# A change to a kernel

A Trainium2 kernel in raw Bass. Each change is traced through the code before it is run; then its result is given, and at the end why.

## The inputs

From the reference program:

~~~python
D_MODEL = 2048
BATCH = 1
SEQ = 256
DEPTH = 1
GRID_W = 64
CTX_LEN = 256
HA = 8
DK_A = 128
DV_A = 128
WK_A = HA * DK_A
WA = HA * DV_A
CHUNK_A = 64
POOL_WINDOWS = (2, 4, 8, 16)
N_POOL = 4
POOL_GW = 256
WB = N_POOL * POOL_GW
HQ = 8
HKV = 2
GQ = HQ // HKV
HD = 128
WC = HQ * HD
WINDOW = 128
BLOCK_Q = 128
ROPE_THETA = 10000.0
N_BRANCH = 3
BRANCH_W = 1024
D_FF = 4 * D_MODEL
N_ADA = 6
LN_EPS = 1e-5
RMS_EPS = 1e-6
ALPHA = (2.0 * DEPTH) ** 0.25
BETA = (8.0 * DEPTH) ** -0.25
COL_AQ = 0
COL_AI = COL_AQ + WK_A
COL_AG = COL_AI + WA
COL_AFF = COL_AG + WA
COL_AFB = COL_AFF + WK_A
COL_B = COL_AFB + WK_A
COL_CQ = COL_B + WB
COL_CK = COL_CQ + WC
COL_CV = COL_CK + HKV * HD
COL_GATE = COL_CV + HKV * HD
N_COLS = COL_GATE + N_BRANCH * D_MODEL
kernel_name = 'hybrid_dit_hgrn2_pool_swa_trunk'
_drawn_inputs = setup_inputs
def setup_inputs(seed: int = 0) -> dict:
    key = jax.random.key(seed)
    ks = jax.random.split(key, 20)
    def nrm(k, shape, s):
        return jax.random.normal(k, shape, jnp.float32) * s
    return {
        'x': nrm(ks[0], (BATCH, SEQ, D_MODEL), 1.0),
        'c': nrm(ks[1], (BATCH, D_MODEL), 1.0),
        'ctx': nrm(ks[2], (BATCH, CTX_LEN, D_MODEL), 1.0),
        'c_ctx': nrm(ks[3], (D_MODEL,), 1.0),
        'w_ada': nrm(ks[4], (DEPTH, D_MODEL, N_ADA * D_MODEL), 0.3 * D_MODEL ** -0.5),
        'b_ada': nrm(ks[5], (DEPTH, N_ADA * D_MODEL), 0.02),
        'w_in': nrm(ks[6], (DEPTH, D_MODEL, N_COLS), D_MODEL ** -0.5),
        'hgrn_lb': nrm(ks[7], (DEPTH, 2, WK_A), 0.1),
        'hgrn_norm': 1.0 + nrm(ks[8], (DEPTH, WA), 0.1),
        'pool_w': nrm(ks[9], (DEPTH, N_POOL, POOL_GW, POOL_GW), POOL_GW ** -0.5),
        'pool_scale': 1.0 + nrm(ks[10], (DEPTH, WB), 0.1),
        'attn_sink': nrm(ks[11], (DEPTH, HQ), 0.5),
        'w_branch': nrm(ks[12], (DEPTH, N_BRANCH, BRANCH_W, D_MODEL), BRANCH_W ** -0.5),
        'w_out': nrm(ks[13], (DEPTH, D_MODEL, D_MODEL), BETA * D_MODEL ** -0.5),
        'ln1_g': 1.0 + nrm(ks[14], (DEPTH, D_MODEL), 0.1),
        'ln1_b': nrm(ks[15], (DEPTH, D_MODEL), 0.02),
        'w_ff1': nrm(ks[16], (DEPTH, D_MODEL, D_FF), D_MODEL ** -0.5),
        'w_ff2': nrm(ks[17], (DEPTH, D_FF, D_MODEL), BETA * D_FF ** -0.5),
        'ln2_g': 1.0 + nrm(ks[18], (DEPTH, D_MODEL), 0.1),
        'ln2_b': nrm(ks[19], (DEPTH, D_MODEL), 0.02),
    }
def setup_inputs(seed=0):
    import zlib
    import numpy as np
    out = dict(_drawn_inputs(seed))
    spreads = {}
    factors = {'ctx': 8.0,
     'c_ctx': 8.0,
     'b_ada': 3.76,
     'hgrn_norm': 23.758,
     'pool_scale': 8.0,
     'attn_sink': 8.0,
     'ln1_b': 2.745,
     'ln2_b': 2.931}
    for name, (base, spread) in spreads.items():
        noise = np.random.default_rng([zlib.crc32(name.encode()), seed]).standard_normal(out[name].shape)
        drawn = base * np.exp(spread * noise) if base else spread * noise
        out[name] = jnp.asarray(drawn.astype(out[name].dtype))
    for name, factor in factors.items():
        out[name] = (out[name] * factor).astype(out[name].dtype)
    return out
~~~

## The kernel

This version passes the check below. Parts that the changes do not touch are left out, as marked.

~~~python
from contextlib import ExitStack
import numpy as np
import concourse.bass as bass
from concourse import mybir
F32 = mybir.dt.float32
F32R = mybir.dt.float32r
U8 = mybir.dt.uint8
ALU = mybir.AluOpType
ACT = mybir.ActivationFunctionType
AX = mybir.AxisListType.X
P = 128
D = 2048
T = 256
C = 256
KT = D // P
PW = 512
CK = 4
HEADS = 8
HD = 128
GRID_W = 64
ALPHA = 2.0 ** 0.25
# ... lines 22 to 27 left out
PAN_AQ, PAN_AI, PAN_AG, PAN_AF, PAN_B, PAN_CQ, PAN_CKV, PAN_GATE = 0, 2, 4, 6, 10, 12, 14, 15
V_C, V_CC, V_BADA, V_NORM, V_PSC, V_L1G, V_L1B, V_L2G, V_L2B, V_SINK, NV = (
    0, 16, 32, 128, 136, 144, 160, 176, 192, 208, 216)
K_ID, K_TRI, K_COS, K_SIN, K_SEL, NK = 0, 128, 384, 640, 896, 898
PAIRED = "sa" * 4
GATED = ("sa" * 4 + "ss") * 2
# ... lines 34 to 44 stand in the diff
class Phase:
    former = None
    def __init__(self, name, n, body, panels, before):
        self.name, self.n, self.body, self.panels = name, n, body, panels
        (self.r0, self.c0, self.a0, self.g0, self.u0, self.f0) = before
        self.at = [l for l, kind in enumerate(body) if kind == "s"] + [len(body)]
# ... lines 51 to 87 left out
    out, before, former = {}, (0, 0, 0, 0, 0, {"A": 0, "V": 0}), None
# ... lines 89 to 91 left out
        before, former = out[name].after(), panels[-1][2]
    return out
PH = phases()
KINDS = "".join(body * n for _, n, body, _ in PHASES)
def reuse_needs(ph, its, local):
    split, sums = [], []
    for it in its:
        before = KINDS[:max(0, ph.r0 + it * len(ph.body) + local - 3)]
# ... lines 100 to 103 left out
def build(nc, vecs, cst, rcnt, masks, xT, w_ada, w_in, pool_w, w_br, w_out, w_f1, w_f2, outT):
    with ExitStack() as ctx:
        KB = 1024
# ... lines 107 to 109 left out
        def at(name, shape, off, dt=F32):
            return nc.alloc_sbuf_tensor_at(name, shape, dt, offset=base + int(off))
# ... lines 112 to 114 left out
        hL = at("hL", [P, KT, 2, T], 64 * KB, F32R)
        acc = at("acc", [P, KT, T], 64 * KB)
# ... lines 117 to 124 left out
        ax = at("ax", [P, KT, T], 96 * KB)
        res = at("res", [P, KT, T], 112 * KB)
        xin = at("xin", [P, KT, 2, T], 128 * KB)
        kk = at("kk", [P, 2 * HEADS, T], 128 * KB)
        lf = at("lf", [P, 2 * HEADS, T], 144 * KB)
        mT = at("mT", [P, KT, T], 128 * KB)
        yR = [at("yR0", [P, HEADS, 2, T], 144 * KB, F32R), at("yR1", [P, HEADS, 2, T], 168 * KB, F32R)]
        h2 = at("h2", [P, KT, 2, T], 128 * KB, F32R)
        vl = at("vl", [P, 2, HEADS * HD], 160 * KB)
        vc = at("vc", [P, 2, HEADS * HD], 168 * KB)
# ... lines 135 to 143 left out
        z4 = at("z4", [P, 4, C + T], 192 * KB)
        kc = at("kc", [P, 4, C], 200 * KB)
        kcT = at("kcT", [P, 4 * C], 204 * KB)
        zLs = [at("zL0", [P, C + T], 208 * KB), at("zL1", [P, C + T], 212 * KB)]
        zm = at("zm", [P, C + T], 214 * KB)
# ... lines 149 to 154 left out
        gz = at("gz", [P, 2, T], 192 * KB)
        pin = at("pin", [P, 2, 272], 160 * KB)
# ... lines 157 to 164 stand in the diff
        asum = at("asum", [P, PW], 210 * KB)
        sg = at("sg", [P, 4, T], 212 * KB)
        mu = at("mu", [P, T], 208 * KB)
        rstd = at("rstd", [P, T], 209 * KB)
        cs = at("cs", [P, NK], 216 * KB)
        vv = at("vv", [P, NV], 216 * KB + 3616)
        mk = at("mk", [P, 7, P], 216 * KB + 4480, U8)
        sm = at("sm", [P, 2, KT], 216 * KB + 5376)
        mods1 = at("mods1", [P, 2 * KT, 2], 216 * KB + 5504)
        mods2 = at("mods2", [P, 4 * KT], 216 * KB + 5760)
        col = at("col", [P, 2, 8], 216 * KB + 6080)
        ones = at("ones", [P, P], 222 * KB)
        main = ctx.enter_context(nc.psum_tensor("main", [P, 4, 512], F32))
        side = ctx.enter_context(nc.psum_tensor("side", [P, 4, 512], F32))
        ADA_PS = 448
        def sem(name):
            return ctx.enter_context(nc.semaphore(name))
        raw_full = [sem(f"raw_full{i}") for i in range(4)]
        hi_made, lo_made, ada_used = sem("hi_made"), sem("lo_made"), sem("ada_used")
        released = {"w_used": sem("w_used"), "blk_done": sem("blk_done")}
        w_used, blk_done = released["w_used"], released["blk_done"]
        freed = {"A": sem("freed_by_act"), "V": sem("freed_by_dve")}
        (cst_in, x_in, pool_ld, ax_ld, stored, silu_sig, silu_in, silu_hi, silu_lo, mods_ps, h_tmp, h_hi, h_lo,
# ... lines 188 to 201 stand in the diff
                eng.sem_inc(passed, 1)
        def head_blocks(t, g, h):
# ... lines 204 to 209 stand in the diff
        @block.sync
        def _(sp):
            def load(name, it, local, src, its=None):
                ph = PH[name]
                split, sums, former = reuse_needs(ph, its or (it,), local)
                slot, _ = ph.raw(0, local)
                first = its[0] if its else it
                if "s" in former and first * ph.ns + split > 0:
                    wait(sp, lo_made, it * ph.ns + split)
                if "a" in former:
                    wait(sp, ada_used, it * ph.na + sums)
                sp.dma_start(raw[:, slot].rearrange("p a b -> p (a b)"), src).then_inc(raw_full[slot], 16)
            for n in range(32):
# ... lines 223 to 253 stand in the diff
            with sp.Fori(0, 4) as f:
                for half, w in enumerate((w_f1, w_f2)):
# ... lines 256 to 259 left out
        def _(act):
            A = nc.scalar.activation
            drain = nc.scalar.drain
            def split(name, it, s):
                ph = PH[name]
                slot, full = ph.raw(it, ph.at[s])
                wait(act, raw_full[slot], full)
                if name != "ada" or s >= 2:
                    which, count = ph.released(it, s)
                    wait(act, released[which], count)
                nc.scalar.copy(whi[:, ph.parity(s)], raw[:, slot]).then_inc(hi_made, 1)
            def blk(name, it, panel, b):
                wait(act, blk_done, PH[name].blocks_before(it, panel) + (b + 1))
# ... lines 273 to 288 left out
            for t in range(3):
# ... lines 290 to 296 left out
                for b in range(4):
                    blk("vals", 0, t, b)
                    if t < 2:
                        dst = (vc, vl)[b // 2][:, b % 2, PW * t:PW * (t + 1)]
                    elif b < 2:
                        dst = ak[:, b]
                    else:
                        dst = av[:, 2 * (b - 2):2 * (b - 1)].rearrange("p a n -> p (a n)")
                    nc.scalar.copy(dst, main[:, b]).then_inc(freed["A"], 1)
            def key_copy(it):
                wait(act, key_tr, it + 1)
                nc.scalar.copy(kcT[:], side[:, 0:2].rearrange("p a b -> p (a b)")).then_inc(key_cp, 1)
# ... lines 309 to 349 stand in the diff
                        nc.scalar.copy(q_t[:, b], main[:, b, 0:T]).then_inc(freed["A"], 1)
                if k == 5:
# ... lines 352 to 367 left out
            for i in range(2):
                for k in range(12):
# ... lines 370 to 384 left out
                    if k % 4 == 3 and k < 8:
                        for b in range(4):
                            blk("mix", i, k // 4, b)
                            if k == 3:
                                A(ya[:, i * 4 + b], main[:, b, 0:T], ACT.Sigmoid).then_inc(gs_sig, 1)
                            else:
                                nc.scalar.copy(cq[:, i * 4 + b], main[:, b, 0:T]).then_inc(freed["A"], 1)
# ... lines 392 to 405 stand in the diff
                    if h == 0 and k == 0:
# ... lines 407 to 434 left out
            for b in range(8):
                wait(act, pool_ps, b // 2 * 2 + 2 if b < 6 else b + 1)
                A(xb[:, b], side[:, (b % 7) // 2, (b % 7) % 2 * T:(b % 7) % 2 * T + T], ACT.Identity,
                  scale=vv[:, V_PSC + b:V_PSC + b + 1]).then_inc(pool_y, 1)
            act.dma_start(ax[:], xT.rearrange("p (k v t) -> p k v t", v=2, t=T)[:, :, 1]).then_inc(ax_ld, 16)
            with act.Fori(0, 2) as h:
                def residual(k):
                    if k == 5:
                        wait(act, ax_ld, 16)
                        nc.scalar.mul(ax[:, bass.ts(h, 8)], ax[:, bass.ts(h, 8)], ALPHA).then_inc(ax_in, 1)
                gates(2, h, residual)
            with act.Fori(0, 4) as i:
# ... lines 447 to 452 stand in the diff
                    wait(act, cen_done, 4 * n + q + 1)
                    A(sqb[:, 4 * q:4 * q + 4], res[:, 4 * q:4 * q + 4], ACT.Square).then_inc(sq_done, 1)
                wait(act, var_ps, n + 1)
                A(rstd[:], side[:, 1, 0:T], ACT.Ln, scale=1.0 / D, bias=LN_EPS)
# ... lines 457 to 466 stand in the diff
                        split("mlp", f * 8 + i, k + 1)
                with act.Fori(0, 3) as i:
                    for k in range(4):
                        split("mlp", f * 8 + i + 4, k + 1)
                for k in range(3 if last else 4):
                    split("mlp", f * 8 + 7, k + 1)
            with act.Fori(0, 3) as f:
# ... lines 474 to 481 stand in the diff
        def _(pool):
# ... lines 483 to 485 left out
            TT = nc.gpsimd.tensor_tensor
            drain = nc.gpsimd.drain
            def two_parts(out, src, count):
                one = ones[:, 0:1] if len(src.shape) == 2 else ones[:, 0:1].unsqueeze(2)
# ... lines 490 to 505 left out
            for i in range(2):
                for k in range(8):
# ... lines 508 to 510 left out
                        pool.wait_ge((o_ps, y_done)[k], i)
# ... lines 512 to 518 stand in the diff
                                      st[:, bass.ts(i + 2, 4)].rearrange("p e d -> p (e d)")).then_inc(vg_in, 1)
# ... lines 520 to 570 left out
            with pool.Fori(0, 2) as h:
                for p in range(2):
                    rows = bass.ds(h * 8 + 4 * p, 4)
# ... lines 574 to 579 stand in the diff
                    for b in range(4):
                        drain()
                        wait(pool, freed["V"], f * 32 + i * 4 + (PH["mlp"].f0["V"] + b + 1))
# ... lines 583 to 586 left out
        def _(dve):
            TT, TS, STT = nc.vector.tensor_tensor, nc.vector.tensor_scalar, nc.vector.scalar_tensor_tensor
            drain = nc.vector.drain
            def split(name, it, s):
                ph = PH[name]
                dve.wait_ge(hi_made, ph.split_count(it, s))
                slot, par = ph.raw(0, ph.at[s])[0], ph.parity(s)
                TT(wlo[:, par], raw[:, slot], whi[:, par].bitcast(F32), ALU.subtract).then_inc(lo_made, 1)
            def blk(name, it, panel, b):
                dve.wait_ge(blk_done, PH[name].blocks_before(it, panel) + (b + 1))
            def ada_sum(name, it, local, n, k):
                slot, full = PH[name].raw(it, local)
                wait(dve, raw_full[slot], full)
                if k == 0:
                    dve.wait_ge(asum_ps, n + 1)
                for j in range(CK):
                    s = sm[:, 0, k * CK + j:k * CK + j + 1]
                    if k == 0 and j == 0:
                        last = TS(asum[:], raw[:, slot, j], s, None, ALU.mult)
                    else:
                        drain()
                        last = STT(asum[:], raw[:, slot, j], s, asum[:], ALU.mult, ALU.add)
                last.then_inc(ada_used, 1)
# ... lines 610 to 640 left out
            for s in range(1, 13):
# ... lines 642 to 693 stand in the diff
                q4 = q_t[:, bass.ts(i, 4)]
# ... lines 695 to 718 left out
            def outputs(i):
# ... lines 720 to 723 left out
                for e in range(4):
                    last = STT(ya[:, i * 4 + e], lv[1][:, 1, e], vv[:, i * 4 + (V_NORM + e):i * 4 + (V_NORM + e + 1)],
                               ya[:, i * 4 + e], ALU.mult, ALU.mult)
                last.then_inc(y_done, 1)
# ... lines 728 to 733 stand in the diff
                        level_scores(i, k - 2)
# ... lines 735 to 741 left out
                    if k == 3:
                        for b in range(4):
                            blk("mix", i, 0, b)
                            dve.wait_ge(gs_sig, i * 4 + (b + 1))
                            TT(ya[:, i * 4 + b], ya[:, i * 4 + b], main[:, b, 0:T],
                               ALU.mult).then_inc(freed["V"], 1)
                    if k == 11:
                        for b in range(4):
# ... lines 750 to 773 stand in the diff
                                if j == 2:
                                    last.then_inc(m_done, 1)
# ... lines 776 to 800 left out
            with dve.Fori(0, 2) as h:
                gates(1, h, lambda k: None)
            with dve.Fori(0, 2) as h:
# ... lines 804 to 812 stand in the diff
                for k in range(4):
                    split("out", i, k + 1)
                for b in range(4):
                    blk("out", i, 0, b)
# ... lines 817 to 823 stand in the diff
                    TT(r4, r4, mu[:].unsqueeze(1).to_broadcast([P, 4, T]), ALU.subtract).then_inc(cen_done, 1)
                dve.wait_ge(rstd_in, n + 1)
# ... lines 826 to 851 stand in the diff
                        split("mlp", f * 8 + i, k + 1)
                    for b in range(4):
                        dve.wait_ge(hid_lo, f * 16 + i * 4 + (b + 1))
                        blk("mlp", f * 8 + i, 0, b)
                        nc.vector.tensor_scalar_max(sqb[:, b], main[:, b, 0:T], 0.0).then_inc(freed["V"], 1)
                def second(i, n):
# ... lines 858 to 871 left out
            for k in range(KT):
# ... lines 873 to 883 stand in the diff
            def bank(name, it, panel, b):
                ph = PH[name]
# ... lines 886 to 895 left out
            def panel(name, it, n, first, x, with_ctx=False, ready=None, between=lambda k: None):
                chunks = PH[name].panels[n][0]
                for k in range(chunks):
                    par = weights(name, it, first + k)
                    if ready is not None:
                        ready(k)
                    for b in range(4):
                        if k == 0:
                            bank(name, it, n, b)
                        for j in range(CK):
                            kt = k * CK + j
                            w_hi, w_lo = (w[:, par, j, P * b:P * (b + 1)] for w in (whi, wlo))
                            start, stop = kt == 0, kt == chunks * CK - 1
                            if with_ctx:
                                mm(main[:, b, 0:C], w_hi, hC[:, kt, 0], start=start, stop=False)
                                mm(main[:, b, 0:C], w_hi, hC[:, kt, 1], start=False, stop=False)
                                mm(main[:, b, 0:C], w_lo, hC[:, kt, 0], start=False, stop=stop)
                                last = three(main[:, b, C:], w_hi, w_lo, hL[:, kt, 0], hL[:, kt, 1],
                                             False, stop, skip=True)
                            else:
                                last = three(main[:, b, 0:T], w_hi, w_lo, x[:, kt, 0], x[:, kt, 1], start, stop)
                        if k == chunks - 1:
                            last.then_inc(blk_done, 1)
                    if k < chunks - 1:
                        last.then_inc(w_used, 1)
                    between(k)
# ... lines 922 to 928 left out
            for t in range(8):
# ... lines 930 to 939 left out
                last.then_inc(blk_done, 1)
# ... lines 941 to 946 stand in the diff
                for k in range(4):
                    par = weights("vals", 0, 4 * t + k)
                    inputs_ready(k)
                    for b in range(4):
# ... lines 951 to 953 left out
                        for j in range(CK):
# ... lines 955 to 957 left out
                            last = mm(main[:, b], x[:, kt, 1, tile], whi[:, par, j], start=False, stop=kt == KT - 1)
                        if k == 3:
# ... lines 960 to 965 stand in the diff
                    if k == 0:
                        bank("vals", 0, 2, b)
# ... lines 968 to 985 left out
                    if k == 3:
# ... lines 987 to 1023 stand in the diff
                if k:
# ... lines 1025 to 1043 left out
            with pe.Fori(0, 2) as i:
# ... lines 1045 to 1053 left out
                                      start=True, stop=True)
                        last.then_inc(o_ms, 1)
# ... lines 1056 to 1071 stand in the diff
                    u = k
                    if u < 8:
# ... lines 1074 to 1124 left out
            with pe.Fori(0, 4) as i:
                panel("out", i, 0, 0, mR, ready=lambda k: pe.wait_ge(m_lo, k + 1))
                for b in range(4):
                    pe.wait_ge(freed["V"], i * 4 + (PH["out"].f0["V"] + b + 1))
                    sums(0, res[:, i * 4 + b], False, False)
            sums(0, mu[:], False, True).then_inc(mean_ps, 1)
# ... lines 1131 to 1137 stand in the diff
                pe.wait_ge(res_done, k + 1)
                last = sums(0, res[:, k], k == 0, k == KT - 1)
# ... lines 1140 to 1196 left out
~~~

## The check

Each version is built for the chip and then run in the instruction-level simulator with its race detector on. The run must end, and the outputs must be finite and agree with the reference within bounds. A version can fail by a data race, a semaphore race, a deadlock, NaN or inf, wrong values, a read of memory that it has not written, or a refusal by the build. The simulator fills memory that was never written with NaN and refuses most reads of bytes that still belong to an earlier tile.

## Change 1, to the kernel above

~~~diff
--- before.py
+++ after.py
@@ -34,11 +34,12 @@
 BRANCHES = (0, 2, 1)
 PHASES = [
     ("ada", 1, "s" * 32, [(4, 1, "A")] * 8),
-    ("vals", 1, "s" * 12, [(4, 4, "A")] * 3),
+    ("vals", 1, "sa" * 12, [(4, 4, "A")] * 3),
     ("forget", 4, PAIRED, [(4, 4, "A")]),
-    ("query", 1, "s" * 8, [(4, 4, "A"), (4, 4, "V")]),
+    ("query", 1, "sss" + "sa" * 4 + "s", [(4, 4, "A"), (4, 4, "V")]),
     ("mix", 2, "s" * 12, [(4, 4, "V"), (4, 4, "A"), (4, 4, "V")]),
-    ("gates", 6, GATED, [(4, 4, "A"), (2, 4, "V")] * 2),
+    ("gates", 4, GATED, [(4, 4, "A"), (2, 4, "V")] * 2),
+    ("last", 2, "s" * 12, [(4, 4, "A"), (2, 4, "V")] * 2),
     ("out", 4, "ssss", [(4, 4, "V")]),
     ("mlp", 32, "ssss", [(4, 4, "V")]),
 ]
@@ -157,8 +158,7 @@
         win = [at("win0", [P, 2, 272], 160 * KB + 2304), at("win1", [P, 2, 272], 160 * KB + 4608)]
         pd = at("pd", [P, HEADS, T], 200 * KB)
         sqb = at("sqb", [P, KT, T], 192 * KB)
-        x_t = at("x_t", [P, 2, T], 204 * KB)
-        h_t = at("h_t", [P, 2, T], 206 * KB)
+        h4 = at("h4", [P, 4, T], 204 * KB)
         vg = at("vg", [P, 2, PW], 208 * KB)
         sg_st = at("sg_st", [P, 2, PW], 212 * KB)
         avg = at("avg", [P, 4, HD], 208 * KB)
@@ -188,14 +188,14 @@
          am_used, z_log, z_arg, key_in, key_tr, key_cp, st_ps, st_cp, asum_done, asum_ps, lv_arg, lv_exp,
          lv_op, lv_sc, lv_cp, vg_in, o_exp, o_op, o_ps, o_sq, o_ms, o_rs, y_done, gs_sig, at_sw, at_rot, at_v,
          at_sc, at_max, at_exp, at_norm, at_tr, at_cp, at_o, at_y, zero_set, y_lo, sg_in, pool_diff, pool_ps,
-         pool_y, m_done, m_hi, m_lo, ax_in, mean_ps, mu_in, cen_done, sq_done, var_ps, rstd_in, h2_tmp, h2_hi,
-         h2_lo, hid_sq, hid_hi, hid_lo, passed, res_done, y_out, cleared) = (sem(x) for x in (
+         pool_y, m_done, m_lo, ax_in, mean_ps, mu_in, cen_done, sq_done, var_ps, rstd_in, h2_tmp, h2_hi,
+         h2_lo, acc_zero, hid_lo, passed, res_done, y_out, cleared) = (sem(x) for x in (
             "cst_in x_in pool_ld ax_ld stored silu_sig silu_in silu_hi silu_lo mods_ps h_tmp h_hi h_lo "
             "am_used z_log z_arg key_in key_tr key_cp st_ps st_cp asum_done asum_ps lv_arg lv_exp "
             "lv_op lv_sc lv_cp vg_in o_exp o_op o_ps o_sq o_ms o_rs y_done gs_sig at_sw at_rot at_v "
             "at_sc at_max at_exp at_norm at_tr at_cp at_o at_y zero_set y_lo sg_in pool_diff pool_ps "
-            "pool_y m_done m_hi m_lo ax_in mean_ps mu_in cen_done sq_done var_ps rstd_in h2_tmp h2_hi "
-            "h2_lo hid_sq hid_hi hid_lo passed res_done y_out cleared").split())
+            "pool_y m_done m_lo ax_in mean_ps mu_in cen_done sq_done var_ps rstd_in h2_tmp h2_hi "
+            "h2_lo acc_zero hid_lo passed res_done y_out cleared").split())
         def wait(eng, semaphore, value):
             eng.wait_ge(semaphore, value)
             if not isinstance(value, int):
@@ -204,6 +204,8 @@
             return t[:, bass.ts(g, 4)].rearrange("p e (n a h) -> p (e n) a h", a=2, h=h)
         def level_blocks(t, h):
             return t.rearrange("p e (n a h) -> p (e n) a h", a=2, h=h)
+        def branch_phase(j, h):
+            return ("gates", h + 2 * j) if j < 2 else ("last", h)
         def keys_of(unit):
             return slice(384, 512) if unit % 2 == 0 else slice(256, 384)
         block = ctx.enter_context(nc.Block())
@@ -223,31 +225,39 @@
                 load("ada", 0, n, w_ada[n])
             for n, panel in enumerate((PAN_AI, PAN_AI + 1, PAN_CKV)):
                 for k in range(4):
-                    load("vals", 0, 4 * n + k, w_in[4 * panel + k])
+                    load("vals", 0, 8 * n + 2 * k, w_in[4 * panel + k])
+                    load("vals", 0, 8 * n + 2 * k + 1, w_ada[32 + 4 * n + k])
             def forget(i, its):
                 for k in range(4):
                     load("forget", i, 2 * k, w_in[i * 4 + (4 * PAN_AF + k)], its)
-                    load("forget", i, 2 * k + 1, w_ada[i * 4 + (32 + k)], its)
+                    load("forget", i, 2 * k + 1, w_ada[i * 4 + (44 + k)], its)
             forget(0, None)
             with sp.Fori(1, 4) as i:
                 forget(i, (1, 2, 3))
+            local = 0
             for n in range(8):
-                load("query", 0, n, w_in[4 * PAN_AQ + n])
+                load("query", 0, local, w_in[4 * PAN_AQ + n])
+                local += 1
+                if 3 <= n < 7:
+                    load("query", 0, local, w_ada[60 + n - 3])
+                    local += 1
             with sp.Fori(0, 2) as i:
                 for n, panel in enumerate((PAN_AG, PAN_CQ, PAN_B)):
                     for k in range(4):
                         load("mix", i, 4 * n + k, w_in[i * 4 + (4 * panel + k)], (0, 1))
             for j, branch in enumerate(BRANCHES):
-                its = (2 * j, 2 * j + 1)
+                name, step, offset, its = ("gates", 2, 2 * j, (2 * j, 2 * j + 1)) if j < 2 else ("last", 1, 0, (0, 1))
                 with sp.Fori(0, 2) as h:
+                    it = h + offset
                     for p in range(2):
+                        first = 10 * p if j < 2 else 6 * p
                         for k in range(4):
-                            load("gates", h + 2 * j, 10 * p + 2 * k,
+                            load(name, it, first + step * k,
                                  w_in[h * 8 + (4 * (PAN_GATE + 4 * branch + p) + k)], its)
-                            load("gates", h + 2 * j, 10 * p + 2 * k + 1, w_ada[h * 8 + (48 + 16 * j + 4 * p + k)],
-                                 its)
+                            if j < 2:
+                                load(name, it, first + 2 * k + 1, w_ada[h * 8 + (64 + 16 * j + 4 * p + k)], its)
                         for k in range(2):
-                            load("gates", h + 2 * j, 10 * p + 8 + k, w_br[h * 4 + (8 * branch + 2 * p + k)], its)
+                            load(name, it, first + 4 * step + k, w_br[h * 4 + (8 * branch + 2 * p + k)], its)
             with sp.Fori(0, 4) as i:
                 for k in range(4):
                     load("out", i, k, w_out[i * 4 + k], range(4))
@@ -309,41 +319,52 @@
             def state_copy(it):
                 wait(act, st_ps, it + 1)
                 nc.scalar.copy(st[:, bass.ts(it, 4)].rearrange("p a b -> p (a b)"), side[:, 2]).then_inc(st_cp, 1)
-            def gate_pair(it, n):
-                for b in (2 * n, 2 * n + 1):
-                    L = zLs[b % 2]
-                    drain()
-                    A(L[:], z4[:, b], ACT.Abs)
-                    drain()
-                    A(L[:], L[:], ACT.Exp, scale=-1.0)
-                    drain()
-                    A(L[:], L[:], ACT.Ln, bias=1.0).then_inc(z_log, 1)
-                for b in (2 * n, 2 * n + 1):
-                    wait(act, z_arg, it * 4 + (b + 1))
-                    A(kk[:, it * 4 + b], zm[:, C:], ACT.Exp, scale=-1.0)
-                    A(kc[:, b], zLs[b % 2][:, 0:C], ACT.Exp).then_inc(key_in, 1)
+            def gate_log(it, b):
+                L = zLs[b % 2]
+                drain()
+                A(L[:], z4[:, b], ACT.Abs)
+                drain()
+                A(L[:], L[:], ACT.Exp, scale=-1.0)
+                drain()
+                A(L[:], L[:], ACT.Ln, bias=1.0).then_inc(z_log, 1)
+            def gate_keys(it, b):
+                wait(act, z_arg, it * 4 + (b + 1))
+                A(kk[:, it * 4 + b], zm[:, C:], ACT.Exp, scale=-1.0)
+                A(kc[:, b], zLs[b % 2][:, 0:C], ACT.Exp).then_inc(key_in, 1)
             def logits_out(it):
                 drain()
                 for b in range(4):
                     blk("forget", it, 0, b)
                     nc.scalar.copy(z4[:, b], main[:, b]).then_inc(freed["A"], 1)
             nc.scalar.preload_act_table_set("natural_log_exp_and_others")
+            def forget(it, second):
+                for k in range(4):
+                    split("forget", it, k + 1)
+                    if second and k == 0:
+                        key_copy(it - 2)
+                    if second and k == 1:
+                        state_copy(it - 2)
+                    if k:
+                        gate_keys(it - 1, k - 1)
+                    gate_log(it - 1, k)
+                gate_keys(it - 1, 3)
+                logits_out(it)
             for k in range(4):
                 split("forget", 0, k + 1)
             logits_out(0)
-            with act.Fori(1, 4) as i:
-                for k in range(4):
-                    split("forget", i, k + 1)
-                    if k < 2:
-                        gate_pair(i - 1, k)
-                    if k == 3:
-                        key_copy(i - 1)
-                logits_out(i)
-                state_copy(i - 1)
+            forget(1, False)
+            with act.Fori(2, 4) as i:
+                forget(i, True)
             for k in range(8):
                 split("query", 0, k + 1)
-                if k in (0, 2):
-                    gate_pair(3, k // 2)
+                if k == 0:
+                    key_copy(2)
+                if k == 1:
+                    state_copy(2)
+                if 1 <= k < 5:
+                    gate_keys(3, k - 1)
+                if k < 4:
+                    gate_log(3, k)
                 if k == 3:
                     for b in range(4):
                         blk("query", 0, 0, b)
@@ -392,14 +413,14 @@
             wait(act, vg_in, 2)
             swap(0)
             def gates(j, h, between):
-                it = h + 2 * j
+                name, it = branch_phase(j, h)
                 for k in range(12):
-                    split("gates", it, k + 1)
+                    split(name, it, k + 1)
                     between(k)
                     if k in (3, 9):
                         p = k // 6
                         for b in range(4):
-                            blk("gates", it, 2 * p, b)
+                            blk(name, it, 2 * p, b)
                             A(sg[:, b], main[:, b, 0:T], ACT.Sigmoid).then_inc(freed["A"], 1)
             for h in range(2):
                 def attend(k):
@@ -447,6 +468,7 @@
                 for k in range(4):
                     split("out", i, k + 1)
             def norm(n):
+                nc.scalar.preload_act_table_set("natural_log_exp_and_others")
                 wait(act, mean_ps, n + 1)
                 A(mu[:], side[:, 0, 0:T], ACT.Copy, scale=1.0 / D).then_inc(mu_in, 1)
                 for q in range(4):
@@ -457,10 +479,15 @@
                 drain()
                 A(rstd[:], rstd[:], ACT.Exp, scale=-0.5).then_inc(rstd_in, 1)
             norm(0)
-            for k in range(KT):
-                wait(act, h2_tmp, k + 1)
-                nc.scalar.mul(ax[:, k], x_t[:, k % 2], ALPHA)
-                nc.scalar.copy(h2[:, k, 0], h_t[:, k % 2]).then_inc(h2_hi, 1)
+            for q in range(4):
+                wait(act, h2_tmp, q + 1)
+                for k in range(4 * q, 4 * q + 4):
+                    last = A(h2[:, k, 0], res[:, k], ACT.Identity, scale=mods2[:, 2 * KT + k:2 * KT + k + 1],
+                             bias=mods2[:, KT + k:KT + k + 1])
+                last.then_inc(h2_hi, 1)
+                for k in range(4 * q, 4 * q + 4):
+                    A(ax[:, k], res[:, k], ACT.Identity, scale=vv[:, V_L1G + k:V_L1G + k + 1],
+                      bias=vv[:, V_L1B + k:V_L1B + k + 1])
             def mlp(f, last):
                 with act.Fori(0, 4) as i:
                     for k in range(4):
@@ -474,8 +501,8 @@
                 mlp(f, False)
             mlp(3, True)
             norm(1)
-            wait(act, y_out, 4)
             for q in range(4):
+                wait(act, y_out, q + 1)
                 act.dma_start(outT[:, 4 * q:4 * q + 4], acc[:, 4 * q:4 * q + 4]).then_inc(stored, 16)
             wait(act, stored, 64)
         @block.gpsimd
@@ -512,7 +539,7 @@
                     level_args(i, k)
                 drain()
                 if i == 0:
-                    pool.wait_ge(asum_ps, 5)
+                    pool.wait_ge(asum_ps, 9)
                 nc.gpsimd.tensor_copy(vg[:], vl[:, :, bass.ts(i, PW)])
                 nc.gpsimd.tensor_copy(sg_st[:, 0], st[:, bass.ts(i, 4)].rearrange("p e d -> p (e d)"))
                 nc.gpsimd.tensor_copy(sg_st[:, 1],
@@ -574,6 +601,7 @@
                     drain()
                     wait(pool, m_done, h * 8 + (4 * p + 4))
                     two_parts([mR[:, rows, n] for n in range(2)], mT[:, rows], m_lo)
+            nc.gpsimd.memset(acc[:], 0.0).then_inc(acc_zero, 1)
             pool.sem_inc(hid_lo, 4)
             with pool.Fori(0, 4) as f:
                 with pool.Fori(0, 4) as i:
@@ -642,52 +670,52 @@
                 split("vals", 0, s)
                 if s == 1:
                     modulate()
-            def gate_pair(it, n, backward):
-                for b in (2 * n, 2 * n + 1):
-                    L, z = zLs[b % 2], z4[:, b]
-                    drain()
-                    dve.wait_ge(z_log, it * 4 + (b + 1))
-                    if b:
-                        dve.wait_ge(key_in, it * 4 + b)
-                    STT(zm[:], z, 0.0, L[:], ALU.max, ALU.add)
-                    STT(z, z, 0.0, L[:], ALU.min, ALU.subtract)
-                    drain()
-                    one = ones[:, 0:1].to_broadcast([P, C])
-                    dst, lat, ctx_f = lf[:, it * 4 + b], z4[:, b, C:], z4[:, b, 0:C]
-                    if backward:
-                        back = L[:, C:]
-                        nc.vector.tensor_tensor_scan(back[:, ::-1], one, lat[:, ::-1], 0.0, ALU.mult, ALU.add)
-                        nc.vector.memset(L[:, 0:1], 0.0)
-                        nc.vector.tensor_tensor_scan(L[:, 1:C], one[:, 1:], ctx_f[:, 0:C - 1], 0.0,
-                                                     ALU.mult, ALU.add)
-                    else:
-                        nc.vector.tensor_tensor_scan(dst, one, lat, 0.0, ALU.mult, ALU.add)
-                        nc.vector.memset(L[:, C - 1:C], 0.0)
-                        nc.vector.tensor_tensor_scan(L[:, 0:C - 1][:, ::-1], one[:, 1:], ctx_f[:, 1:][:, ::-1], 0.0,
-                                                     ALU.mult, ALU.add)
-                    drain()
-                    if backward:
-                        nc.vector.tensor_copy(dst, back)
-                    TT(L[:, 0:C], L[:, 0:C], zm[:, 0:C], ALU.subtract).then_inc(z_arg, 1)
+                ada_sum("vals", 0, 2 * s - 1, (s - 1) // 4, (s - 1) % 4)
+            def gate_block(it, b, backward):
+                L, z = zLs[b % 2], z4[:, b]
+                drain()
+                dve.wait_ge(z_log, it * 4 + (b + 1))
+                if b:
+                    dve.wait_ge(key_in, it * 4 + b)
+                STT(zm[:], z, 0.0, L[:], ALU.max, ALU.add)
+                STT(z, z, 0.0, L[:], ALU.min, ALU.subtract)
+                drain()
+                one = ones[:, 0:1].to_broadcast([P, C])
+                dst, lat, ctx_f = lf[:, it * 4 + b], z4[:, b, C:], z4[:, b, 0:C]
+                if backward:
+                    back = L[:, C:]
+                    nc.vector.tensor_tensor_scan(back[:, ::-1], one, lat[:, ::-1], 0.0, ALU.mult, ALU.add)
+                    nc.vector.memset(L[:, 0:1], 0.0)
+                    nc.vector.tensor_tensor_scan(L[:, 1:C], one[:, 1:], ctx_f[:, 0:C - 1], 0.0,
+                                                 ALU.mult, ALU.add)
+                else:
+                    nc.vector.tensor_tensor_scan(dst, one, lat, 0.0, ALU.mult, ALU.add)
+                    nc.vector.memset(L[:, C - 1:C], 0.0)
+                    nc.vector.tensor_tensor_scan(L[:, 0:C - 1][:, ::-1], one[:, 1:], ctx_f[:, 1:][:, ::-1], 0.0,
+                                                 ALU.mult, ALU.add)
+                drain()
+                if backward:
+                    nc.vector.tensor_copy(dst, back)
+                TT(L[:, 0:C], L[:, 0:C], zm[:, 0:C], ALU.subtract).then_inc(z_arg, 1)
             def forget(it, backward):
                 for k in range(4):
                     split("forget", it, k + 1)
-                    ada_sum("forget", it, 2 * k + 1, it, k)
-                    if k < 2 and backward is not None:
-                        gate_pair(it - 1, k, backward)
+                    ada_sum("forget", it, 2 * k + 1, it + 3, k)
+                    if backward is not None:
+                        gate_block(it - 1, k, backward)
             forget(0, None)
             with dve.Fori(1, 3) as i:
                 forget(i, False)
             forget(3, True)
             for k in range(8):
                 split("query", 0, k + 1)
-                if k in (0, 2):
-                    gate_pair(3, k // 2, True)
+                if k < 4:
+                    gate_block(3, k, True)
+                if 3 <= k < 7:
+                    ada_sum("query", 0, 4 + 2 * (k - 3), 7, k - 3)
             for b in range(4):
                 blk("query", 0, 1, b)
                 nc.vector.tensor_copy(q_t[:, 4 + b], main[:, b, 0:T]).then_inc(freed["V"], 1)
-            dve.wait_ge(asum_ps, 5)
-            TT(mods2[:, 0:KT], side[:, 3, ADA_PS:ADA_PS + KT], vv[:, V_BADA + 32:V_BADA + 48], ALU.add)
             def level_operands(i, k):
                 h = LEVELS[k]
                 t = lv[k % 2]
@@ -728,6 +756,10 @@
             for i in range(2):
                 for k in range(12):
                     split("mix", i, k + 1)
+                    if i == k == 0:
+                        dve.wait_ge(asum_ps, 9)
+                        TT(mods2[:, 0:2 * KT], side[:, 3, ADA_PS:ADA_PS + 2 * KT], vv[:, V_BADA + 32:V_BADA + 64],
+                           ALU.add)
                     if i and k == 0:
                         outputs(0)
                     if 2 <= k < 11:
@@ -750,24 +782,24 @@
                             blk("mix", i, 2, b)
                             nc.vector.tensor_copy(xb[:, i * 4 + b], main[:, b, 0:T]).then_inc(freed["V"], 1)
             def gates(j, h, between):
-                it = h + 2 * j
+                name, it = branch_phase(j, h)
                 for k in range(12):
-                    split("gates", it, k + 1)
+                    split(name, it, k + 1)
                     p, q = k // 6, k % 6
-                    if q < 4:
-                        ada_sum("gates", it, 10 * p + 2 * q + 1, h * 2 + (4 + 4 * j + p), q)
+                    if q < 4 and j < 2:
+                        ada_sum("gates", it, 10 * p + 2 * q + 1, h * 2 + (8 + 4 * j + p), q)
                     between(k)
                     if q == 5:
                         for b in range(4):
-                            blk("gates", it, 2 * p + 1, b)
+                            blk(name, it, 2 * p + 1, b)
                             dst = mT[:, h * 8 + (4 * p + b)]
                             if j == 0:
-                                dve.wait_ge(freed["A"], it * 8 + (PH["gates"].f0["A"] + 4 * p + b + 1))
+                                dve.wait_ge(freed["A"], it * 8 + (PH[name].f0["A"] + 4 * p + b + 1))
                                 TT(dst, sg[:, b], main[:, b, 0:T], ALU.mult).then_inc(freed["V"], 1)
                             else:
                                 dve.sem_inc(passed, 1)
                                 drain()
-                                dve.wait_ge(freed["A"], it * 8 + (PH["gates"].f0["A"] + 4 * p + b + 1))
+                                dve.wait_ge(freed["A"], it * 8 + (PH[name].f0["A"] + 4 * p + b + 1))
                                 TT(gz[:, b % 2], sg[:, b], main[:, b, 0:T], ALU.mult).then_inc(freed["V"], 1)
                                 drain()
                                 last = TT(dst, dst, gz[:, b % 2], ALU.add)
@@ -804,9 +836,18 @@
                 gates(2, h, lambda k: None)
             dve.wait_ge(asum_ps, 17)
             drain()
-            TT(mods2[:, KT:], side[:, 3, ADA_PS + KT:ADA_PS + 4 * KT], vv[:, V_BADA + 48:V_BADA + 96], ALU.add)
+            TT(mods2[:, 2 * KT:], side[:, 3, ADA_PS + 2 * KT:ADA_PS + 4 * KT], vv[:, V_BADA + 64:V_BADA + 96], ALU.add)
             drain()
-            TS(mods2[:, 2 * KT:3 * KT], mods2[:, 2 * KT:3 * KT], 1.0, None, ALU.add)
+            l1g, l1b = vv[:, V_L1G:V_L1G + KT], vv[:, V_L1B:V_L1B + KT]
+            sh2, sc2 = mods2[:, KT:2 * KT], mods2[:, 2 * KT:3 * KT]
+            shift = mods1[:, 0:KT, 0]
+            STT(shift, sc2, 1.0, l1b, ALU.add, ALU.mult)
+            drain()
+            TT(sh2, sh2, shift, ALU.add)
+            STT(sc2, sc2, 1.0, l1g, ALU.add, ALU.mult)
+            drain()
+            TS(vv[:, V_L1G:V_L1G + 2 * KT], vv[:, V_L1G:V_L1G + 2 * KT], ALPHA, None, ALU.mult)
+            drain()
             nc.vector.memset(mu[:], 0.0).then_inc(zero_set, 1)
             dve.wait_ge(ax_in, 2)
             with dve.Fori(0, 4) as i:
@@ -817,7 +858,7 @@
                     n = i * 4 + b
                     STT(res[:, n], main[:, b, 0:T], mods2[:, bass.ds(n, 1)], ax[:, n],
                         ALU.mult, ALU.add).then_inc(freed["V"], 1)
-            def norm(n, gain, shift, then):
+            def norm(n, then):
                 dve.wait_ge(mu_in, n + 1)
                 for q in range(4):
                     r4 = res[:, 4 * q:4 * q + 4]
@@ -826,26 +867,21 @@
                 for q in range(4):
                     r4 = res[:, 4 * q:4 * q + 4]
                     drain()
-                    TT(r4, r4, rstd[:].unsqueeze(1).to_broadcast([P, 4, T]), ALU.mult)
-                    drain()
-                    for k in range(4 * q, 4 * q + 4):
-                        then(k, vv[:, gain + k:gain + k + 1], vv[:, shift + k:shift + k + 1])
-            def h2_rest(k):
-                dve.wait_ge(h2_hi, k + 1)
-                TT(h2[:, k, 1], h_t[:, k % 2], h2[:, k, 0].bitcast(F32), ALU.subtract).then_inc(h2_lo, 1)
-            def to_mlp(k, gain, shift):
-                if k >= 2:
-                    drain()
-                TS(x_t[:, k % 2], res[:, k], gain, shift, ALU.mult, ALU.add)
-                drain()
-                TS(h_t[:, k % 2], x_t[:, k % 2], mods2[:, 2 * KT + k:2 * KT + k + 1], mods2[:, KT + k:KT + k + 1],
-                   ALU.mult, ALU.add).then_inc(h2_tmp, 1)
-                if k:
-                    h2_rest(k - 1)
-            norm(0, V_L1G, V_L1B, to_mlp)
-            h2_rest(KT - 1)
-            drain()
-            nc.vector.memset(acc[:], 0.0)
+                    last = TT(r4, r4, rstd[:].unsqueeze(1).to_broadcast([P, 4, T]), ALU.mult)
+                    then(q, last)
+            def to_mlp(q, last):
+                last.then_inc(h2_tmp, 1)
+                drain()
+                for n in range(4):
+                    k = 4 * q + n
+                    TS(h4[:, n], res[:, k], mods2[:, 2 * KT + k:2 * KT + k + 1], mods2[:, KT + k:KT + k + 1],
+                       ALU.mult, ALU.add)
+                drain()
+                dve.wait_ge(h2_hi, q + 1)
+                rows = slice(4 * q, 4 * q + 4)
+                TT(h2[:, rows, 1], h4[:], h2[:, rows, 0].bitcast(F32), ALU.subtract).then_inc(h2_lo, 1)
+            norm(0, to_mlp)
+            dve.wait_ge(acc_zero, 1)
             def mlp(f, last):
                 with dve.Fori(0, 4) as i:
                     for k in range(4):
@@ -873,11 +909,13 @@
                 STT(res[:, k], acc[:, k], mods2[:, 3 * KT + k:3 * KT + k + 1], ax[:, k],
                     ALU.mult, ALU.add).then_inc(res_done, 1)
             drain()
-            def to_out(k, gain, shift):
-                last = TS(acc[:, k], res[:, k], gain, shift, ALU.mult, ALU.add)
-                if k % 4 == 3:
-                    last.then_inc(y_out, 1)
-            norm(1, V_L2G, V_L2B, to_out)
+            def to_out(q, last):
+                drain()
+                for k in range(4 * q, 4 * q + 4):
+                    last = TS(acc[:, k], res[:, k], vv[:, V_L2G + k:V_L2G + k + 1], vv[:, V_L2B + k:V_L2B + k + 1],
+                              ALU.mult, ALU.add)
+                last.then_inc(y_out, 1)
+            norm(1, to_out)
         @block.tensor
         def _(pe):
             mm = nc.tensor.matmul
@@ -941,6 +979,13 @@
                 if t:
                     turn(t - 1).then_inc(am_used, 1)
             turn(7).then_inc(mods_ps, 1)
+            def ada_turn(n):
+                pe.wait_ge(ada_used, n * 4 + 4)
+                for b in range(4):
+                    last = mm(side[:, 3, bass.ds(n * 4 + (ADA_PS + b), 1)], asum[:, P * b:P * (b + 1)],
+                              ones[:, 0:1], start=True, stop=True)
+                last.then_inc(asum_ps, 1)
+            mm(side[0:1, 3, 511:512], ones[:, 0:1], ones[:, 0:1], start=True, stop=True).then_inc(asum_ps, 1)
             def inputs_ready(k):
                 pe.wait_ge(h_lo, 4 * k + 4)
             for t in range(2):
@@ -960,6 +1005,8 @@
                             last.then_inc(blk_done, 1)
                     if k < 3:
                         last.then_inc(w_used, 1)
+                    if t and k == 0:
+                        ada_turn(t - 1)
             for k in range(4):
                 par = weights("vals", 0, 8 + k)
                 for b in range(4):
@@ -987,37 +1034,48 @@
                         last.then_inc(blk_done, 1)
                 if k < 3:
                     last.then_inc(w_used, 1)
-            def ada_turn(n):
-                pe.wait_ge(ada_used, n * 4 + 4)
+                if k == 0:
+                    ada_turn(1)
+            def keys_turned(it):
+                pe.wait_ge(key_in, it * 4 + 4)
+                for n in range(8):
+                    last = nc.tensor.transpose(side[:, n // 4, P * (n % 4):P * (n % 4 + 1)],
+                                               kc[:, n // 2, P * (n % 2):P * (n % 2 + 1)], cs[:, K_ID:K_ID + P])
+                last.then_inc(key_tr, 1)
+            def states(it):
+                pe.wait_ge(key_cp, it + 1)
                 for b in range(4):
-                    last = mm(side[:, 3, bass.ds(n * 4 + (ADA_PS + b), 1)], asum[:, P * b:P * (b + 1)],
-                              ones[:, 0:1], start=True, stop=True)
-                last.then_inc(asum_ps, 1)
-            def keys_and_states(it, k):
-                if k == 0:
-                    ada_turn(it)
-                if k == 2:
-                    pe.wait_ge(key_in, it * 4 + 4)
-                    for n in range(8):
-                        last = nc.tensor.transpose(side[:, n // 4, P * (n % 4):P * (n % 4 + 1)],
-                                                   kc[:, n // 2, P * (n % 2):P * (n % 2 + 1)], cs[:, K_ID:K_ID + P])
-                    last.then_inc(key_tr, 1)
-                if k == 3:
-                    pe.wait_ge(key_cp, it + 1)
-                    for b in range(4):
-                        head = HEADS_OF(it, b)
-                        for tile in range(2):
-                            last = mm(side[:, 2, HD * b:HD * (b + 1)], kcT[:, C * b + P * tile:C * b + P * (tile + 1)],
-                                      vc[:, tile, head], start=tile == 0, stop=tile == 1)
-                    last.then_inc(st_ps, 1)
+                    head = HEADS_OF(it, b)
+                    for tile in range(2):
+                        last = mm(side[:, 2, HD * b:HD * (b + 1)], kcT[:, C * b + P * tile:C * b + P * (tile + 1)],
+                                  vc[:, tile, head], start=tile == 0, stop=tile == 1)
+                last.then_inc(st_ps, 1)
             def HEADS_OF(it, b):
                 return bass.ds((it % 2) * PW + HD * b, HD)
-            mm(side[0:1, 3, 511:512], ones[:, 0:1], ones[:, 0:1], start=True, stop=True).then_inc(asum_ps, 1)
-            panel("forget", 0, 0, 0, None, with_ctx=True)
-            with pe.Fori(1, 4) as i:
-                panel("forget", i, 0, 0, None, with_ctx=True, between=lambda k: keys_and_states(i - 1, k))
-            panel("query", 0, 0, 0, hL, between=lambda k: keys_and_states(3, k) if k == 0 else None)
-            panel("query", 0, 1, 4, hL, between=lambda k: keys_and_states(3, k + 2) if k < 2 else None)
+            def forget(it, second):
+                def between(k):
+                    if k == 0:
+                        ada_turn(it + 2)
+                        if second:
+                            states(it - 2)
+                    if k == 3 and not (isinstance(it, int) and it == 0):
+                        keys_turned(it - 1)
+                panel("forget", it, 0, 0, None, with_ctx=True, between=between)
+            forget(0, False)
+            forget(1, False)
+            with pe.Fori(2, 4) as i:
+                forget(i, True)
+            def query(k):
+                if k == 0:
+                    ada_turn(6)
+                    states(2)
+                if k == 4:
+                    keys_turned(3)
+                if k == 5:
+                    states(3)
+            panel("query", 0, 0, 0, hL, between=query)
+            panel("query", 0, 1, 4, hL, between=lambda k: query(k + 4))
+            ada_turn(7)
             def level(i, k):
                 h = LEVELS[k]
                 pe.wait_ge(lv_op, i * 9 + (k + 1))
@@ -1056,16 +1114,16 @@
                 for n in range(3):
                     panel("mix", i, n, 4 * n, hL, between=lambda k, n=n: beside(4 * n + k))
             def branch(j, h, between):
-                it = h + 2 * j
+                name, it = branch_phase(j, h)
                 for p in range(2):
-                    panel("gates", it, 2 * p, 6 * p, hL, between=lambda k: between(6 * p + k))
+                    panel(name, it, 2 * p, 6 * p, hL, between=lambda k: between(6 * p + k))
                     def after(k):
                         between(6 * p + 4 + k)
-                        if k == 1:
+                        if k == 1 and j < 2:
                             if j == 0:
                                 pe.wait_ge(at_y, h * 4 + (1 + 3 * p))
-                            ada_turn(h * 2 + (4 + 4 * j + p))
-                    panel("gates", it, 2 * p + 1, 6 * p + 4, yR[j % 2], ready=lambda k: pe.wait_ge(y_lo, j + 1),
+                            ada_turn(h * 2 + (8 + 4 * j + p))
+                    panel(name, it, 2 * p + 1, 6 * p + 4, yR[j % 2], ready=lambda k: pe.wait_ge(y_lo, j + 1),
                           between=after)
             with pe.Fori(0, 2) as h:
                 def attend(k):
@@ -1131,7 +1189,7 @@
             squares(0)
             with pe.Fori(0, 4) as f:
                 with pe.Fori(0, 4) as i:
-                    panel("mlp", f * 8 + i, 0, 0, h2, ready=lambda k: pe.wait_ge(h2_lo, 4 * k + 4))
+                    panel("mlp", f * 8 + i, 0, 0, h2, ready=lambda k: pe.wait_ge(h2_lo, k + 1))
                 with pe.Fori(0, 4) as i:
                     panel("mlp", f * 8 + i + 4, 0, 0, hid, ready=lambda k: pe.wait_ge(hid_lo, f * 16 + (4 * k + 8)))
             for k in range(KT):
~~~

### Trace

1. Hunks in order.
- PHASES: `vals` 24 chunks, `query` 12, `gates` 4 trips, new `last` 2 trips.
- `h4` at 204 KB replaces `x_t` and `h_t`.
- Semaphores: drops `m_hi`, `hid_sq`, `hid_hi`; adds `acc_zero`. `branch_phase` is new.
- SP: `w_ada` loads redistributed.
- Act: `gate_log`/`gate_keys` replace `gate_pair`; `key_copy`/`state_copy` move later; table preload in `norm`; `h2`/`ax` made by Identity; output DMAs wait per quarter.
- Pool: waits `asum_ps` 9; zeroes `acc`.
- DVE: sums in `vals` and `query`; `gate_block`; `mods2` in two halves; folded affine; quarter-wise norm.
- PE: `ada_turn` earlier; keys and states split; `h2_lo` counted by quarters.

2. Chunk bookkeeping. `vals` loads `w_ada` 32..43, `forget` 44..59, `query` 60..63, `gates` 64+16j+8h+4p+k, up to 95. That is all 96 chunks once. `"sss" + "sa" * 4 + "s"` puts s at 0,1,2,3,5,7,9,11 and a at 4,6,8,10. SP loads those locals, and `4 + 2 * (k - 3)` reads 4,6,8,10. Body lengths 32,24,8,12,12,20,12,4,4 are multiples of four, so slots stay fixed per local in loops.

3. Does `last` reuse a slot too soon? Trip 0 local 1 replaces a `gates` "a" chunk, while trip 1 replaces an "s". The combining lines of `reuse_needs` are left out, but `load` tests both `"s" in former` and `"a" in former`. Relative split counts at local 1 are S-2 on both trips. At local 0 they are S-2 and S-3; the larger only asks for a split whose chunk is already loaded. `mix` after `query` gives the same kind of pair. The printed lines show no cycle.

4. Sum turns. The initial matmul makes `asum_ps` 1. `ada_sum` n=0 waits 1; n=1 waits 2, from `ada_turn(0)` at t=1, k=0, which waits `ada_used` 4 from DVE s=4. That s=4 first makes the weights chunk PE has just used. `ada_turn(1)` waits 8, from s=8. `forget` trip 0 turns 2 (12 sums, from s=12); trips 1..3 turn 3,4,5; `query` turns 6 at k=0, which frees n=7 at DVE k=3; the last turn waits 32. Gates use n = 8..11, then 12..15, ending at `asum_ps` 17. Columns 448+4n+b end at 511. The counts close.

5. Could that early matmul into `side[0:1, 3, 511:512]` collide with DVE reading modulation results after `mods_ps`? The Trainium skill's PSUM page says different engines must not share a bank and quadrant at once, even at other columns. `turn`'s bank is left out, as is that DVE read, so this stays open. For the later turns, `ada_used` 4 follows `modulate()` on DVE. The `vals` use of `asum` (210..212 KB) also meets buffers whose offsets are left out. Printed neighbours `zL0` 208..210 and `zL1` 212..214 do not overlap.

6. Gate chain. At k Act runs `gate_keys(k-1)` then `gate_log(k)`. DVE block b waits `z_log` it*4+b+1 and, for b>0, `key_in` it*4+b. Thus `zm` has been read before it is rewritten. For b=0 the new `z_log` comes after Act's `gate_keys(it-1, 3)` and `gate_log`'s first `drain()`. `gate_log(2)` rewrites `zL0` only after `gate_keys(1)` saw `z_arg` for block 1, past all DVE work on block 0. `logits_out` refills `z4` after `gate_keys(.., 3)`. Each wait points to earlier work.

7. Keys and states. In `forget(1)`, k=3, PE turns keys 0 on `key_in` 4; Act reaches it after split 4, which needs only chunk 2's `w_used`. In `forget(2)`, Act k=0 copies keys on `key_tr` 1, PE k=0 makes states on `key_cp` 1, Act k=1 copies on `st_ps` 1. PE posts `w_used` before `between`, so Act's split 2 proceeds. `kc` is rewritten from k=1, after `key_copy` waited for the transposes. `kcT` is rewritten after `state_copy` waited for its readers. In `query`, keys 3 turn at k=4 on `key_in` 16, supplied by Act k=4 after DVE k=3; `states(3)` needs `key_cp` 4. Act's body at k=5 is left out; PE's turning points there are still k=4 and k=5, as before. No cycle appears.

8. First half of `mods2`. DVE waits `asum_ps` 9 at mix k=0; `ada_turn(7)` follows `query`. Could PE already write bank 3? The level matmuls wait `lv_op`; the printed DVE loop puts this read ahead of its level work, though the exact `lv_op` lines are left out. Pool's `vg` overlaps `asum` at 210 KB, and its wait rose to 9, covering the last read by PE.

9. Zeroing `acc` early. `acc` lies at 64..80 KB, inside `hL` (64..96). Pool's preceding wait reaches `m_done` 16, given after DVE saw the final branch blocks; PE's last `hL` matmul precedes those blocks, and matmuls finish in program order. Could `mR` be there too, still needed by `out`? Pool writes `mR` from `m_done` 4 while PE still reads all of `hL`, so the working kernel cannot have placed it there. DVE waits `acc_zero` before accumulating.

10. Folded affine. `shift` = (1+sc)·b, then drain, then sh+shift and (1+sc)·g, drain, then gain and bias times ALPHA over columns 144..175. Then h = xn·g(1+sc)+b(1+sc)+sh and `ax` = ALPHA·(xn·g+b): the old algebra. `mods1` serves as scratch long after modulation. The +1 on scale is inside the STT, so the removed `TS` is accounted for.

11. Quarter norm. `h4` (204..208 KB) overlaps `sqb` rows 12..15, which PE has finished because `rstd_in` follows `var_ps`. Act waits `h2_tmp` q+1, writes four high parts, and the last posts `h2_hi`; ScalarE's queue is strict FIFO. DVE drains, forms `h4`, waits q+1, subtracts. PE chunk k waits `h2_lo` k+1, matching kt 4k..4k+3. Act's `ax` writes precede its later splits, whose `hi_made` DVE awaits before the final residual. Identity's possible fused rounding is compensated by the low part.

12. Output. `y_out` rises once per quarter after four TS; Act stores quarter q at q+1, and `stored` reaches 64. `branch_phase` gives `last` its own `it` and `f0`, and `gates(2, ..)` skips sums on both DVE and PE.

13. Weighing: no printed line yields a certain fault. The riskiest new access is Pool's memset over `hL`, closed by `wait(pool, m_done, ...)` at 16. What remains is a possible bank or buffer clash in `vals` behind unseen lines. The forecast is a pass.

Verdict before the run: it passes the check (chance of passing: 72 in 100).

### Result

The version passed the check.

## Why change 1 passed

A near version failed with a data race:

~~~text
PsumBankConflict: PSUM bank conflict (core 0): DVE READ(side) and the earlier PE WRITE(side) both use PSUM bank 7, partitions 0-31, and nothing orders them: the earlier instruction is PE instruction #3073 and engine DVE is only synchronized with PE instructions through #3069.
Prior Instruction I-8617 :  PE Matmult out=[dt.float32@side_set+2015:[[2048, 128], [1, 1]]] in=[dt.float32@ones_116_set:[[128, 128], [1, 1]], dt.float32@asum_105_set+384:[[512, 128], [1, 128]]] start_tensor_calc=True stop_tensor_calc=True tile_size=(128, 128) tile_position=(0, 0)  update:S[asum_ps]++1
[cut]
~~~

From that version to this one:

~~~diff
--- before.py
+++ after.py
@@ -717,6 +717,4 @@
                 blk("query", 0, 1, b)
                 nc.vector.tensor_copy(q_t[:, 4 + b], main[:, b, 0:T]).then_inc(freed["V"], 1)
-            dve.wait_ge(asum_ps, 5)
-            TT(mods2[:, 0:KT], side[:, 3, ADA_PS:ADA_PS + KT], vv[:, V_BADA + 32:V_BADA + 48], ALU.add)
             def level_operands(i, k):
                 h = LEVELS[k]
@@ -759,4 +757,8 @@
                 for k in range(12):
                     split("mix", i, k + 1)
+                    if i == k == 0:
+                        dve.wait_ge(asum_ps, 9)
+                        TT(mods2[:, 0:2 * KT], side[:, 3, ADA_PS:ADA_PS + 2 * KT], vv[:, V_BADA + 32:V_BADA + 64],
+                           ALU.add)
                     if i and k == 0:
                         outputs(0)
@@ -835,5 +837,5 @@
             dve.wait_ge(asum_ps, 17)
             drain()
-            TT(mods2[:, KT:], side[:, 3, ADA_PS + KT:ADA_PS + 4 * KT], vv[:, V_BADA + 48:V_BADA + 96], ALU.add)
+            TT(mods2[:, 2 * KT:], side[:, 3, ADA_PS + 2 * KT:ADA_PS + 4 * KT], vv[:, V_BADA + 64:V_BADA + 96], ALU.add)
             drain()
             l1g, l1b = vv[:, V_L1G:V_L1G + KT], vv[:, V_L1B:V_L1B + KT]
~~~

The riskiest place is DVE's first read of `side[:, 3, ...]` into `mods2`. The change moves more sums ahead of it, so PE now makes turns 0 to 7 by the end of `query`. With the initial increment, `asum_ps` reaches 9 only when `ada_turn(7)` is complete. `dve.wait_ge(asum_ps, 9)` therefore orders the read after every earlier turn.

The near version kept `dve.wait_ge(asum_ps, 5)` after the last `query` block. Five covers the initial matmul and turns 0 to 3, and the block wait covers the panel, but `ada_turn(7)` comes after that panel. The message names its final matmul: offset 2015 is 3·512 + 479, and 479 is 448 + 4·7 + 3. It carries `asum_ps`, is PE #3073, and DVE is ordered only through #3069. #3070 to #3073 are four instructions, as many as the matmuls of one turn.

DVE read columns 448 to 463, so no element was shared. The deciding rule is from the Trainium skill's PSUM page: two engines must not be in one bank and 32-partition quadrant together. The message applies it to bank 7, partitions 0-31.

Before the change, a wait of 5 was right: turns 0 to 3 preceded it, and turn 4 came only in `gates`, behind `at_y`.

On a chip. No chip run of this version is shown, and a pass in the simulator leaves that open.

The trace in hindsight. Step 8, with the counts in step 4, decided it: the read comes after `ada_turn(7)`, and 1 + 8 turns make 9. Step 8 looked at later level matmuls more than at the turn the wait closes. Step 3 rested on the unseen part of `reuse_needs`; step 5 left open the bank of `turn` and the read after `mods_ps`; step 7 rested partly on Act's unseen body at k=5; step 8 on unseen `lv_op` lines; step 9 inferred where `mR` lies. The pass settles these for the simulator's run only.

To carry over. When matmuls are moved ahead of an engine's read of their PSUM bank, recount the semaphore to the last write issued before that read, counting writes to other columns of the bank too.
